# A change to a kernel

A Trainium2 kernel in Tile. Each change is traced through the code before it is run; then its result is given, and at the end why.

## The inputs

From the reference program:

~~~python
D_MODEL = 1024
BATCH = 1
SEQ = 1024
DEPTH = 2
N_CONV_LAYERS = DEPTH // 2
N_ATTN_LAYERS = DEPTH - N_CONV_LAYERS
N_HEADS = 8
HEAD_DIM = D_MODEL // (2 * N_HEADS)
V_HEAD_DIM = 2 * HEAD_DIM
CONV_WIDTH = 31
FFN_CONV_WIDTH = 3
D_FF = ((8 * D_MODEL // 3 + 255) // 256) * 256
N_BUCKETS = 32
MAX_DISTANCE = 128
MAX_EXACT = N_BUCKETS // 2
Q_BLOCK = 128
EPS = 1e-6
kernel_name = "yoco_conformer_diffattn_hybrid"
_drawn_inputs = setup_inputs
def setup_inputs(seed: int = 0) -> dict:
    key = jax.random.key(seed)
    ks = jax.random.split(key, 25)
    f32 = jnp.float32
    def nrm(k, shape, s):
        return jax.random.normal(k, shape, f32) * s
    D, F, H, A, Bn = D_MODEL, D_FF, N_HEADS, N_CONV_LAYERS, N_ATTN_LAYERS
    return {
        "x": nrm(ks[0], (BATCH, SEQ, D), 1.0),
        "c": nrm(ks[1], (BATCH, D), 1.0),
        "mod_w": nrm(ks[2], (DEPTH, D, 6 * D), D ** -0.5),
        "mod_b": nrm(ks[3], (DEPTH, 6 * D), 0.02),
        "norm_g": 1.0 + nrm(ks[4], (DEPTH, 4, D), 0.05),
        "cm_w1": nrm(ks[5], (A, D, 2 * D), D ** -0.5),
        "cm_b1": nrm(ks[6], (A, 2 * D), 0.02),
        "cm_dw": nrm(ks[7], (A, CONV_WIDTH, D), CONV_WIDTH ** -0.5),
        "cm_dwb": nrm(ks[8], (A, D), 0.02),
        "cm_ln_g": 1.0 + nrm(ks[9], (A, D), 0.05),
        "cm_ln_b": nrm(ks[10], (A, D), 0.02),
        "cm_w2": nrm(ks[11], (A, D, D), D ** -0.5),
        "cm_b2": nrm(ks[12], (A, D), 0.02),
        "kv_norm_g": 1.0 + nrm(ks[13], (D,), 0.05),
        "w_k": nrm(ks[14], (D, H * 2 * HEAD_DIM), D ** -0.5),
        "w_v": nrm(ks[15], (D, H * V_HEAD_DIM), D ** -0.5),
        "w_q": nrm(ks[16], (Bn, D, H * 2 * HEAD_DIM), D ** -0.5),
        "lam": nrm(ks[17], (Bn, 4, HEAD_DIM), 0.1),
        "subln_g": 1.0 + nrm(ks[18], (Bn, V_HEAD_DIM), 0.05),
        "w_o": nrm(ks[19], (Bn, H * V_HEAD_DIM, D), (H * V_HEAD_DIM) ** -0.5),
        "rel_bias": nrm(ks[20], (N_BUCKETS, H), 0.5),
        "ffn_w_in": nrm(ks[21], (DEPTH, D, 2 * F), D ** -0.5),
        "ffn_dw": nrm(ks[22], (DEPTH, FFN_CONV_WIDTH, 2 * F), FFN_CONV_WIDTH ** -0.5),
        "ffn_dwb": nrm(ks[23], (DEPTH, 2 * F), 0.02),
        "ffn_w_out": nrm(ks[24], (DEPTH, F, D), F ** -0.5),
    }
def setup_inputs(seed=0):
    import zlib
    import numpy as np
    out = dict(_drawn_inputs(seed))
    spreads = {}
    factors = {'cm_b1': 4.677, 'cm_ln_b': 3.483, 'lam': 3.822, 'ffn_dwb': 3.51}
    for name, (base, spread) in spreads.items():
        noise = np.random.default_rng([zlib.crc32(name.encode()), seed]).standard_normal(out[name].shape)
        drawn = base * np.exp(spread * noise) if base else spread * noise
        out[name] = __import__('jax').numpy.asarray(drawn.astype(out[name].dtype))
    for name, factor in factors.items():
        out[name] = (out[name] * factor).astype(out[name].dtype)
    return out
~~~

## The kernel

This version passes the check below. Parts that the changes do not touch are left out, as marked.

~~~python
import itertools
import math
from contextlib import ExitStack
import numpy as np
import concourse.bass as bass
import concourse.tile as tile
from concourse import mybir
from concourse.masks import make_identity
from concourse._compat import with_exitstack
F32 = mybir.dt.float32
F32R = mybir.dt.float32r
I32 = mybir.dt.int32
# ... lines 13 to 15 left out
P = 128
S = 1024
# ... lines 18 to 21 left out
NH = 8
HD = 64
F = 2816
FC = F // P
# ... lines 26 to 33 left out
NHT = 8
NDG = 2
NXT = 2
NTAP = 3
NSG = 1
TA, TB = 7, 0
P1, P2, P3, P4 = 1, 1, 0.7, 1
BPOS = [6]
BMID = 4
GPOS = 2
XB = 0
SQA, SQB = 0, 8
NCB, CBE = 44, 60
MB = 10
AE, BE = 52, 52
FBN, WOP = 54, 6
ZB0 = 2
GW = 384
PARTS = [(0, 8), (8, 16), (16, 22)]
PARTS_LAST = [(0, 6), (6, 12), (12, 18), (18, 22)]
COLS = {}
NCOL0 = 2 * 6 * 8 + 2 * 4 * 8
_n = 0
for _name, _w in [("modb", 2 * 6 * 8), ("normg", 2 * 4 * 8), ("kvg", 8), ("b1", 16), ("dw", CW * 8),
                  ("dwb", 8), ("lng", 8), ("lnb", 8), ("fdw", 2 * 3 * 44), ("fdwb", 2 * 44), ("subg", 1)]:
# ... lines 59 to 69 stand in the diff
BSRC = {1: (0, 0), 2: (0, 1), 3: (1, 1)}
TSRC = {5: (0, 0), 4: (0, 1), 7: (1, 0), 6: (1, 1)}
ASRC = {1: 0, 7: 1, 2: 2, 4: 3, 5: 4, 6: 5, 3: 6}
def interleave(main, *others):
    state = [[g, n, a, b, 0] for g, n, a, b in others]
    step = 0
    for _ in main:
        step += 1
        for st in state:
            g, n, a, b, done = st
            want = n if step >= b else int(n * max(0, step - a) / (b - a))
            while st[4] < want:
                if next(g, "end") == "end":
                    st[4] = 10 ** 9
                else:
                    st[4] += 1
    for st in state:
        for _ in st[0]:
            pass
def drain(g):
    for _ in g:
        pass
@with_exitstack
def trunk(ctx: ExitStack, tc: tile.TileContext, x, mw, cols, grow, w1, w2, wk, wv, wq, wo, win, wout, relb, onehot, lamr, out):
    nc = tc.nc
    V, A, G, T = nc.vector, nc.scalar, nc.gpsimd, nc.tensor
    dma = nc.sync.dma_start
    PSUM = bass.MemoryType.PSUM
    cst = ctx.enter_context(tc.tile_pool(name="cst", bufs=1))
    dr = ctx.enter_context(tc.tile_pool(name="dr", bufs=1, space=bass.MemoryType.DRAM))
    hT = ctx.enter_context(tc.tile_pool(name="hT", bufs=NHT))
    front = ExitStack()
    fc = front.enter_context(tc.tile_pool(name="fc", bufs=1))
    wp = front.enter_context(tc.tile_pool(name="wp", bufs=NW))
    big = front.enter_context(tc.tile_pool(name="big", bufs=1))
    pu = front.enter_context(tc.tile_pool(name="pu", bufs=2, space=PSUM))
    py = front.enter_context(tc.tile_pool(name="py", bufs=4, space=PSUM))
    pm = front.enter_context(tc.tile_pool(name="pm", bufs=2, space=PSUM))
    uid = [0]
    def nm(s):
        uid[0] += 1
        return f"{s}_{uid[0]}"
# ... lines 112 to 118 left out
        return pool.tile([P, 512], F32, tag=tag, name=nm(name or "P" + tag))
# ... lines 120 to 122 left out
    G.memset(ones, 1.0)
    crow = fc.tile([P, D], F32, name="crow")
    dma(out=crow, in_=grow[1].broadcast_to([P, D]))
    sv0 = cst.tile([P, NCOL0], F32, name="sv0")
    dma(out=sv0, in_=cols[:, 0:NCOL0])
# ... lines 128 to 149 left out
    def wsplit(src, mk=None):
        raw = wp.tile([P, 1024], F32, tag="raw", bufs=NRAW, name=nm("raw"))
        dma(out=raw, in_=src)
        plan["debt"] += plan["pool"]
        e = V
        if plan["debt"] >= 1.0:
            plan["debt"] -= 1.0
            e = G
        if mk is not None:
# ... lines 159 to 172 left out
    def hpair():
        return hT.tile([P, 512], F32R, tag="h", name=nm("hT")), hT.tile([P, 512], F32R, tag="l", name=nm("hT"))
# ... lines 175 to 185 left out
    def tokmm(act, wsrc, nh, evac, rows_in_turn=False, post=None):
# ... lines 187 to 196 left out
        if rows_in_turn:
            ws = [wsplit(wsrc(nh, pr)) for pr in range(n // 2)]
            for t in range(NT):
# ... lines 200 to 202 left out
                if post is not None:
# ... lines 204 to 206 left out
        for pr in range(n // 2):
            w = wsplit(wsrc(nh, pr))
            for f in (2 * pr, 2 * pr + 1):
# ... lines 210 to 214 left out
        if post is not None:
# ... lines 216 to 222 left out
    ALL = slice(0, D)
    def halfcols(nh):
        return slice(nh * 512, (nh + 1) * 512)
# ... lines 226 to 231 left out
    def transposing(xn, res, *outs, keep=None):
        for k in range(KC):
            ps = pbank(pm, "m")
            for t in range(NT):
                T.transpose(ps[:, t * P:(t + 1) * P], xn[t][:, k * P:(k + 1) * P], ident)
            for r, (mk, scale, shift) in zip(res, outs):
                hf = s2('hf')
                if shift is None:
                    A.activation(hf, ps, AF.Copy, scale=scale[:, k:k + 1])
                else:
                    A.activation(hf, ps, AF.Identity, bias=shift[:, k:k + 1], scale=scale[:, k:k + 1])
                if keep is not None:
                    dma(out=keep[k // 2][:, (k % 2) * 512:(k % 2 + 1) * 512], in_=hf)
                hi, lo = mk()
                V.tensor_copy(hi, hf)
                V.tensor_tensor(out=lo, in0=hf, in1=hi.bitcast(F32), op=ALU.subtract)
                r.append((hi, lo))
            yield
    def transposed(xn, mk, scale, shift):
        res = []
        drain(transposing(xn, [res], (mk, scale, shift)))
# ... lines 253 to 264 left out
    def load_late(y, src):
        xt = s4()
        G.tensor_copy(xt[0:1, 0:1], y[0:1, 0:1])
        dma(out=xt, in_=src)
# ... lines 269 to 288 left out
        dma(out=raw, in_=mw[l, v, k])
# ... lines 290 to 301 left out
    def mod_scale(l, v, g, r):
        yield from mod_col(l, v, r)
        mod_gain(l, g, r)
    def gate_row(l, v, g, r, gdr=None):
        m = sm(8)
        yield from mod_col(l, v, m)
        V.tensor_tensor(out=m, in0=m, in1=col("normg", (l * 4 + g) * 8, 8), op=ALU.mult)
        if gdr is None:
            gdr = dr.tile([1, D], F32, name=nm("gdr"))
        dma(out=gdr[0].rearrange("(k p) -> p k", p=P), in_=m)
        if r is not None:
            dma(out=r, in_=gdr.broadcast_to([P, D]))
# ... lines 314 to 317 left out
    def chain(*gs):
        for g in gs:
            yield from g
    xd = [[dr.tile([P, D], F32, name=f"xd{i}_{t}") for t in range(2 * NT)] for i in range(3)]
    def ffn(l, half, hT, y, gn, ss2, parts=PARTS, last=None):
        def wsrc(part):
            return lambda nh, pr: wout[l, nh, (part[0] // 2) + pr]
        for ip, part in enumerate(parts):
            gts = []
            for i in range(*part):
                ts = []
                for ch in (i, i + FC):
                    ps = pbank(pu, "u")
                    featmm(ps, [wsplit(win[l, ch])], hT)
# ... lines 332 to 352 left out
            for nh in range(2):
                def evac(t, nh, ps):
                    sl = slice(nh * 512, (nh + 1) * 512)
# ... lines 356 to 359 left out
                def post(t, nh):
                    gated(y, t, nh, gn, ss2, G if last and nh == 1 else None)
# ... lines 362 to 364 left out
                yield from tokmm(gts, wsrc(part), nh, evac, last is not None and nh == 1 and end, post if end else None)
    def alongside(f, g):
# ... lines 367 to 372 left out
        drain(g)
    ENDSETS = [[0, 1], [2, 3]]
    def glu(cv, half, c, psa, psg):
# ... lines 376 to 378 left out
        if half == 0:
            G.memset(u[:, 0:HIST], 0.0)
# ... lines 381 to 386 left out
    def conv(cv, c, u, res, csum, ntap, pool, tag):
# ... lines 388 to 402 left out
        if c == 1:
            G.tensor_tensor(out=csum, in0=res[0], in1=acc, op=ALU.add)
        elif c > 1:
            G.tensor_tensor(out=csum, in0=csum, in1=acc, op=ALU.add)
        yield
    def lnorm_stats(cs_, csum, npool, out):
# ... lines 409 to 411 left out
        for k in range(KC):
            V.scalar_tensor_tensor(out=cs_[k], in0=psm, scalar=-1.0 / D, in1=cs_[k], op0=ALU.mult, op1=ALU.add)
            if k < npool:
                sq = csum if k == 0 else s2()
                A.activation(sq, cs_[k], AF.Square)
                if k > 0:
                    G.tensor_tensor(out=csum, in0=csum, in1=sq, op=ALU.add)
# ... lines 419 to 431 left out
    def lnorm_silu(cs_, y, mk, res, pool=()):
        for k in range(KC):
            (G if k in pool else V).tensor_tensor(out=cs_[k], in0=cs_[k], in1=y, op=ALU.mult)
# ... lines 435 to 441 left out
    s_m0, sh_m0, s_f0, sh_f0, s_m1, sh_m1, s_f1, sh_f1 = [c8(f"mod{n}") for n in range(8)]
# ... lines 443 to 457 left out
    cv_open = ExitStack()
    cv = cv_open.enter_context(tc.tile_pool(name="cv", bufs=1))
# ... lines 460 to 472 left out
    trA = transposing(load_x(0), [hTs[0]], (hpair, s_m0, sh_m0))
# ... lines 474 to 497 left out
    for c in range(KC):
# ... lines 499 to 503 left out
        if mm is not None:
            nxt.append(glu(cv, 0, c + 2, *mm))
        drain(g)
        if c == XB:
            drain(transposing(load_x(1), [hTs[1]], (gpair, s_m0, sh_m0)))
# ... lines 509 to 512 left out
    dma(out=b2, in_=grow[0].broadcast_to([P, D]))
    def w2_half(half, zs, between=(), also=iter(())):
# ... lines 515 to 520 left out
        for nh in range(2):
            for _ in tokmm(zs, lambda nh, pr: w2[nh, pr], nh, evac, post=post):
# ... lines 523 to 525 left out
            if nh == 0:
                drain(between)
        return residual(y, ss2, half, lambda t: x[t], lambda t: xd[0][t])
    rA = []
    drain(lnorm_stats(cA, sumA, SQA, rA))
    zA = []
    drain(lnorm_silu(cA, rA[0], hpair, zA, (2, 5, 7)))
    w1_b(BMID)
    drain(gate_row(0, 2, 1, gn_m0))
    xn = w2_half(0, zA, chain(mod_scale(0, 4, 2, s_f0), mod_col(0, 3, sh_f0)))
    w1_b(8)
    hA = transposed(xn, hpair, s_f0, sh_f0)
    cB, rB = [], []
    sumB = cv.tile([P, 512], F32, tag='csum', name='sumB')
    def conv_b():
        for c in range(KC):
            yield from conv(cv, c, us[c], cB, sumB, TB, pm, "m")
        yield from lnorm_stats(cB, sumB, SQB, rB)
    yA, ssA = ytiles("yf"), sm(8)
    f = ffn(0, 0, hA, yA, gn_f0, ssA)
    interleave(itertools.islice(f, 60), (conv_b(), NCB, 0, CBE),
               (chain(gate_row(0, 5, 3, gn_f0), mod_scale(1, 1, 0, s_m1), mod_col(1, 0, sh_m1)), 24, MB, 60))
    zB = []
    alongside(f, lnorm_silu(cB, rB[0], gpair, zB))
    xnA = residual(yA, ssA, 0, lambda t: xd[0][t], lambda t: xd[1][t])
    qd = [[dr.tile([P, 2, 512], F32, name=f"qd{h}_{half}") for half in range(2)] for h in range(NH)]
    kd = [dr.tile([P, 2, S], F32, name=f"kd{h}") for h in range(NH)]
    vd = [dr.tile([NT, P, 2, D], F32, name=f"vd{half}") for half in range(2)]
    od = [[dr.tile([P, 512], F32, name=f"od{h}_{half}") for half in range(2)] for h in range(NH)]
    rbt = cst.tile([P, NH], F32, name="rbt")
    G.memset(rbt, 0.0)
    G.memset(rbt[32:64, :], NEG)
    dma(out=rbt[0:32, :], in_=relb)
    zcol = cst.tile([P, 1], F32, name="zcol")
    G.memset(zcol, 0.0)
    gd = []
    def strips():
        oh = s4()
        dma(out=oh[:, 0:GW], in_=onehot)
        for h in range(NH):
# ... lines 566 to 568 left out
            T.matmul(ps[:, 0:GW], lhsT=lh[:, 0:P], rhs=oh[:, 0:GW], start=True, stop=True)
            st = s2()
            V.tensor_copy(st[:, 0:GW], ps[:, 0:GW])
            V.tensor_scalar(st[:, 0:GW], st[:, 0:GW], st[:, 0:1], None, op0=ALU.subtract)
            g = dr.tile([P * GW], F32, name=f"gd{h}")
            dma(out=g.rearrange("(p w) -> p w", w=GW), in_=st[:, 0:GW])
            gd.append(g)
            yield
    def qkv(half, hq, hkv, also_q=iter(()), also_v=iter(())):
        def stored(ps, scale, dst):
            hl = big.tile([P, 1024], F32R, tag="yf", bufs=4, name=nm("hl"))
            hi, lo = hl[:, 0:512], hl[:, 512:1024]
            if scale is None:
                A.copy(hi, ps)
                V.tensor_tensor(out=lo, in0=ps, in1=hi.bitcast(F32), op=ALU.subtract)
            else:
                A.activation(hi, ps, AF.Copy, scale=scale)
                V.scalar_tensor_tensor(out=lo, in0=ps, scalar=scale, in1=hi.bitcast(F32), op0=ALU.mult, op1=ALU.subtract)
            dma(out=dst, in_=hl.bitcast(F32).rearrange("p (l t) -> p l t", l=2))
        for h in range(NH):
            next(also_q, None)
            ps = pbank(pu, "u")
            featmm(ps, [wsplit(wq[h])], hq)
            stored(ps, 0.125, qd[h][half])
        for h in range(NH):
            ps = pbank(pu, "u")
            featmm(ps, [wsplit(wk[h])], hkv)
            stored(ps, None, kd[h][:, :, half * 512:(half + 1) * 512])
        def evac(t, nh, ps):
            sl = slice(nh * 512, (nh + 1) * 512)
            stored(ps, None, vd[half][t][:, :, sl])
        for nh in range(2):
            for _ in tokmm(hkv, lambda nh, pr: wv[nh, pr], nh, evac):
                next(also_v, None)
        drain(also_v)
    def two_heads(xn):
        res = [], []
        return transposing(xn, res, (hpair, s_m1, sh_m1), (gpair, col("kvg", 0, 8), None)), *res
    trA, hqA, hkvA = two_heads(xnA)
    hB_in = w2_half(1, zB, also=trA)
    cv_open.close()
    plan['pool'] = P2
    hB = []
    qkv(0, hqA, hkvA, strips(), transposing(hB_in, [hB], (hpair, s_f0, sh_f0)))
    lmt = s4()
    dma(out=lmt[:, 0:256], in_=lamr.broadcast_to([P, 256]))
# ... lines 615 to 620 left out
    V.tensor_reduce(l2, prod[:, 0:128].rearrange("p (a d) -> p a d", a=2), AX.X, ALU.add)
# ... lines 622 to 624 left out
    def attn(at, half, ssq):
        nkb_all = (half + 1) * NT
        pend = []
        for h in range(NH):
            K = at.tile([P, 2, 512], F32R, tag="K", name=nm("K"))
            Vh = [at.tile([P, NT, P], F32R, tag=f"V{hl}", name=nm("V")) for hl in range(2)]
            BT = at.tile([P, 256], F32, tag="BT", name=nm("BT"))
            for hl in range(2):
                dma(out=K.bitcast(F32)[hl * 64:(hl + 1) * 64], in_=kd[h][:, hl, 0:512].rearrange("(c d) t -> d c t", c=2))
                dma(out=Vh[hl].bitcast(F32), in_=vd[0][:, :, hl, h * P:(h + 1) * P].rearrange("k p e -> p k e"))
            skew = gd[h][P - 1:P - 1 + P * (GW - 1)].rearrange("(p w) -> p w", w=GW - 1)
            dma(out=BT, in_=skew[:, 0:256])
            for pr in range(2):
                at_a = []
                Q = at.tile([P, 2, 2, 256], F32R, tag="Q", name=nm("Q"))
                for hl in range(2):
                    for dup in range(2):
                        dma(out=Q.bitcast(F32)[dup * 64:(dup + 1) * 64, :, hl, :],
                            in_=qd[h][half][:, hl, pr * 256:(pr + 1) * 256].rearrange("(c d) t -> d c t", c=2))
                for tq in range(2):
                    if tq == 1 and pend:
                        pend.pop()()
                    tl = 2 * pr + tq
# ... lines 648 to 659 left out
                    for c in range(2):
# ... lines 661 to 663 left out
                        for a, b in segs:
                            ps = pbank(pm, "m", "Psc")
                            for hl in range(2):
                                T.matmul(ps[:, 0:b - a], lhsT=Q[:, c, hl, tq * P:(tq + 1) * P], rhs=K[:, c, a:b],
# ... lines 668 to 682 left out
                        V.tensor_reduce(mx[:, c:c + 1], mxc[:, 0:nm_], AX.X, ALU.max, negate=True)
# ... lines 684 to 692 left out
                nkb = half * NT + 2 * pr + 2
                po = pbank(pm, "m", "Pav")
                for g0 in range(0, nkb, 4):
                    g1 = min(g0 + 4, nkb)
                    ah = at.tile([P, 4, 256], F32R, tag="ah", name=nm("ah"))
                    al = at.tile([P, 4, 256], F32R, tag="al", name=nm("al"))
                    for tq in range(2):
                        ge = min(g1, nkb - 1 + tq)
                        n = ge - g0
                        sl = slice(tq * P, (tq + 1) * P)
# ... lines 703 to 708 left out
                        if ge < g1:
                            G.memset(ah.bitcast(F32)[:, n:n + 1, sl], 0.0)
                            G.memset(al.bitcast(F32)[:, n:n + 1, sl], 0.0)
# ... lines 712 to 716 left out
                o = at.tile([P, 256], F32, tag='o', name=nm('o'))
                A.copy(o, po[:, 0:256])
                dma(out=od[h][half][:, pr * 256:(pr + 1) * 256], in_=o)
                sq = at.tile([P, 256], F32, tag='sq', name=nm('sq'))
                A.activation(sq, po[:, 0:256], AF.Square)
                def sums(h=h, pr=pr, sq=sq):
# ... lines 723 to 726 left out
                    i = h * NT + 2 * pr
# ... lines 728 to 733 left out
    def wo_norm(ssq):
        V.tensor_scalar(ssq, ssq, 1.0 / (2 * HD), EPS, op0=ALU.mult, op1=ALU.add)
# ... lines 736 to 739 left out
    def wo_pre(half, yn, mk, act):
        for h in range(NH):
            if h % 2 == 0:
                o2 = big.tile([P, 1024], F32, tag="ym", bufs=4, name=nm("o2"))
                for i in range(2):
                    dma(out=o2[:, i * 512:(i + 1) * 512], in_=od[h + i][half])
            o = o2[:, (h % 2) * 512:(h % 2 + 1) * 512]
            dg = s2("dg")
            diagonals(dg, yn[:, h * NT:(h + 1) * NT])
            ps = pbank(pm, "m")
            T.matmul(ps, lhsT=ones, rhs=dg, start=True, stop=True)
            V.scalar_tensor_tensor(out=o, in0=o, scalar=subg, in1=ps, op0=ALU.mult, op1=ALU.mult)
            hi, lo = mk()
            split(hi, lo, o)
            act.append((hi, lo))
            yield
    def wo_half(half, act, gn, also=iter(())):
        y, ss2 = ytiles("ym"), sm(8)
        def evac(t, nh, ps):
            A.copy(y[t][:, halfcols(nh)], ps)
        def post(t, nh):
            gated(y, t, nh, gn, ss2)
        for nh in range(2):
            for _ in tokmm(act, lambda nh, pr: wo[nh, pr], nh, evac, post=post):
                if nh == 1:
                    next(also, None)
                    next(also, None)
        drain(also)
# ... lines 768 to 774 stand in the diff
    def blocks(t):
        return t.rearrange("p (k two j) -> p two k j", two=2, j=P)
    def sums_t(j, u, v, st):
        dma(out=u, in_=wout[1, 0, j])
        dma(out=v, in_=wout[1, 1, j])
        yield
        u0, u1, v0, v1 = u[:, 0:512], u[:, 512:1024], v[:, 0:512], v[:, 512:1024]
        for o, a, b in ((u0, v0, u0), (v0, v1, v0), (v1, v1, u0), (u1, u1, v1)):
            G.tensor_tensor(out=o, in0=a, in1=b, op=ALU.subtract)
            yield
        st(ftd[j][0], u)
        st(ftd[j][1], v)
# ... lines 787 to 792 stand in the diff
        yield
        G.tensor_tensor(out=y0, in0=x0, in1=y0, op=ALU.subtract)
        yield
# ... lines 796 to 805 stand in the diff
        held = []
        def st(out, in_):
            held.append((out, in_))
        def flush(n):
            while len(held) > n:
                o, i = held.pop(0)
                dma(out=o, in_=i)
        for j in js:
            g = sums_t(j, p4(), p4(), st)
            next(g)
            flush(0)
            yield
            yield from g
        for q in qs:
            x = p4()
            dma(out=x, in_=win[1, q])
            g = sums_s(q, x, p4(), pre_.tile([P, 512], F32, tag="p2", bufs=NPRE // 2, name=nm("p2")), st)
            next(g)
            flush(0)
# ... lines 825 to 831 stand in the diff
    gn_m1 = grow_tile()
    plan['pool'] = P3
# ... lines 834 to 849 stand in the diff
    ab = att.enter_context(tc.tile_pool(name="ab", bufs=1, reuse_waits="tile"))
    psc = att.enter_context(tc.tile_pool(name="psc", bufs=2, space=PSUM, reuse_waits="tile"))
    ptr = att.enter_context(tc.tile_pool(name="ptr", bufs=1, space=PSUM, reuse_waits="tile"))
    pav = att.enter_context(tc.tile_pool(name="pav", bufs=1, space=PSUM, reuse_waits="tile"))
    pf = att.enter_context(tc.tile_pool(name="pf", bufs=1, space=PSUM, reuse_waits="tile"))
# ... lines 855 to 861 stand in the diff
    def wpair():
        return w2k("wh", F32R), w2k("wl", F32R)
    def opair():
        return [opool[0].tile([P, 512], F32R, tag="o", bufs=NHS, name=nm("op")) for _ in range(2)]
    def bsm(n):
        return back.tile([P, n], F32, tag=f"sm{n}", bufs=6, name=nm("sm"))
    def bank(name="P"):
        return bpool[0].tile([P, 512], F32, tag="b", bufs=8, name=nm(name))
    def bnewton(v, n):
        y, t = bsm(n), bsm(n)
        return newton(v, y, t)
    def brms(ss, n):
        V.tensor_scalar(ss, ss, 1.0 / D, EPS, op0=ALU.mult, op1=ALU.add)
        return bnewton(ss, n)
    bplan = {"pool": 0.0, "debt": 0.0}
    def eng():
        bplan["debt"] += bplan["pool"]
        if bplan["debt"] >= 1.0:
            bplan["debt"] -= 1.0
            return G
        return V
    def split_by(hi, lo, src, e):
        A.copy(hi, src)
        e.tensor_tensor(out=lo, in0=src, in1=hi.bitcast(F32), op=ALU.subtract)
    def loaded(src, mk, e=None):
        r = b2k("raw")
        dma(out=r, in_=src)
        pr = mk()
        split_by(*pr, r, e or eng())
        return pr
    def bsquare(src, acc):
        junk = back.tile([P, 1024], mybir.dt.bfloat16, tag="s", bufs=NSS, name=nm("junk"))
        A.activation(junk[:, 0:src.shape[1]], src, AF.Square, accum_out=acc)
    H = {p: [] for p in range(1, 8)}
    H[1], H[2] = hA[0::2], hA[1::2]
    v4 = lambda t: t.rearrange("p (k j) -> p k j", j=P)
    fdx = [dr.tile([P, D], F32, name=f"fdx{q}") for q in range(FC)]
    class First:
        def __init__(self):
            self.u, self.pairs, self.raws = 0, {}, {}
        def load(self, q):
            if q < FC:
                x = b4k("rx")
                dma(out=x, in_=win[1, q])
                self.raws[q] = x
        def prep(self, q, e=None):
            if q >= FC:
                return
            x = self.raws[q]
            for i in range(2):
                hi, lo = wpair()
                src = blocks(x)[:, i]
                split_by(v4(hi), v4(lo), src, e or G)
# ... lines 915 to 921 stand in the diff
            self.u += 1
            if q >= FC:
                return
            if i == 0:
                self.ps, self.x = mk(), b4k("X")
            hi, lo = self.pairs.pop((q, i))
            ps = self.ps
            for j in range(4):
                ah, al = H[1 + i][j]
                w, v = hi[:, j * P:(j + 1) * P], lo[:, j * P:(j + 1) * P]
                T.matmul(ps, lhsT=w, rhs=ah, start=(i == 0 and j == 0), stop=False, skip_group_check=True)
                T.matmul(ps, lhsT=w, rhs=al, start=False, stop=False, skip_group_check=True)
                T.matmul(ps, lhsT=v, rhs=ah, start=False, stop=(j == 3), skip_group_check=True)
            A.copy(self.x[:, (1 - i) * 512:(2 - i) * 512], ps)
            if i == 1:
                store(fdx[q], self.x)
    first = First()
    bg = []
    waiting = []
    now = [None]
    def store(out, in_, steps=1):
        if now[0] is None:
            dma(out=out, in_=in_)
        else:
            waiting.append((now[0] + steps, out, in_))
    def stores(step):
        now[0] = step
        due = [w for w in waiting if step is None or w[0] <= step]
        waiting[:] = [w for w in waiting if step is not None and w[0] > step]
        for _, o, i in due:
            dma(out=o, in_=i)
    def tick(n=1):
        for _ in range(n):
            while bg and next(bg[0], "end") == "end":
                bg.pop(0)
    NTL = NH * NT
# ... lines 958 to 983 stand in the diff
            for half in range(2):
                dma(out=Vh[hl].bitcast(F32)[:, half * NT:(half + 1) * NT, :],
                    in_=vd[half][:, :, hl, h * P:(h + 1) * P].rearrange("k p e -> p k e"))
        VV[h] = Vh
    def scores(i, c):
        h, tl = divmod(i, NT)
        n = (NT + tl + 1) * P
        K, Q = KQ[h]
        ps = psc.tile([P, 1024], F32, tag="sc", name=nm("Psc"))
        for a, b in ((0, 512), (512, max(n, 768))):
            for hl in range(2):
                T.matmul(ps[:, a:b], lhsT=Q[c][:, hl * 512 + tl * P:hl * 512 + (tl + 1) * P], rhs=K[c][:, a:b],
                         start=(hl == 0), stop=(hl == 1))
        SC[i, c] = ps
    def maxima(i):
        h, tl = divmod(i, NT)
        n = (NT + tl + 1) * P
        mx = bsm(2)
        for c in range(2):
            p = ab.tile([P, 1024], F32, tag=f"p{c}", bufs=4 - 2 * c, name=nm("p"))
            V.tensor_tensor_reduce(out=p[:, 0:n], in0=SC.pop((i, c))[:, 0:n], in1=BW[h % 2][:, 1024 - n:1024], scale=-1.0,
                                   scalar=3e38, op0=ALU.add, op1=ALU.min, accum_out=mx[:, c:c + 1])
            PT[i, c] = p
        MX[i] = mx, bsm(1)
    def exps(i):
        n = (NT + i % NT + 1) * P
        mx, r1 = MX[i]
        for c in range(2):
            p = PT[i, c]
            A.activation(p[:, 0:n], p[:, 0:n], AF.Exp, bias=mx[:, c:c + 1], scale=-1.0,
                         accum_out=r0[:, i:i + 1] if c == 0 else r1)
    def difference(i):
        n = (NT + i % NT + 1) * P
        mx, r1 = MX.pop(i)
        V.reciprocal(r1, r1)
        V.scalar_tensor_tensor(out=r1, in0=r0[:, i:i + 1], scalar=neglam, in1=r1, op0=ALU.mult, op1=ALU.mult)
        p, p1 = PT[i, 0], PT.pop((i, 1))
        V.scalar_tensor_tensor(out=p[:, 0:n], in0=p1[:, 0:n], scalar=r1, in1=p[:, 0:n], op0=ALU.mult, op1=ALU.add)
    def turned(i):
        h, tl = divmod(i, NT)
        pr, tq = divmod(tl, 2)
        ah, al = AV[pr]
        nb = NT + tl + 1
        pt = ptr.tile([P, 1024], F32, tag="tr", name=nm("Ptr"))
        p = PT.pop((i, 0))
        for kb in range(nb):
            T.transpose(pt[:, kb * P:(kb + 1) * P], p[:, kb * P:(kb + 1) * P], ident)
        A.copy(ah[:, 0:nb, tq * P:(tq + 1) * P], v4(pt[:, 0:nb * P]))
        TR[i] = pt
    def turned_lo(i):
        h, tl = divmod(i, NT)
        pr, tq = divmod(tl, 2)
        nb = NT + tl + 1
        ah, al = AV[pr]
        sl = slice(tq * P, (tq + 1) * P)
        V.tensor_tensor(out=al[:, 0:nb, sl], in0=v4(TR.pop(i)[:, 0:nb * P]), in1=ah.bitcast(F32)[:, 0:nb, sl], op=ALU.subtract)
    def values(h, pr):
        ah, al = AV[pr]
        nkb = NT + 2 * pr + 2
        po = pav.tile([P, 512], F32, tag="av", name=nm("Pav"))
        Vh = VV[h]
        for kb in range(nkb):
            T.matmul(po[:, 0:256], lhsT=Vh[0][:, kb, :], rhs=ah[:, kb, :], start=(kb == 0), stop=False, skip_group_check=True)
            T.matmul(po[:, 0:256], lhsT=Vh[0][:, kb, :], rhs=al[:, kb, :], start=False, stop=False, skip_group_check=True)
# ... lines 1048 to 1054 stand in the diff
    def squares(po, sq):
        for t in range(2):
            T.matmul(po[:, 256 + t:257 + t], lhsT=sq[:, t * P:(t + 1) * P], rhs=ones[:, 0:1], start=True, stop=True,
                     skip_group_check=True)
    def fbank():
        return pf.tile([P, 512], F32, tag="f", name=nm("Pf"))
    def more(i):
        if i < 4 or i > 32 or i % 2 == 1:
            one_more(fbank)
        tick(2)
    def one_more(mk):
        first.unit(mk)
        if first.u % 2 == 0:
            q = first.u // 2
            if q < FC:
                first.load(q + 1)
                first.prep(q)
# ... lines 1072 to 1078 stand in the diff
    first.load(1)
    first.prep(0)
    bg.append(first.sums(0))
    pairs = {}
    for i in range(NTL + 5):
        if i % NT == 1 and i // NT + 1 < NH:
            load_kq(i // NT + 1)
        if i % NT == 0 and i < NTL:
            load_v(i // NT)
        stores(i)
        if i < NTL:
            maxima(i)
        if 0 <= i - 2 < NTL:
            turned(i - 2)
        if i < NTL:
            exps(i)
        if i + 1 < NTL:
            scores(i + 1, 0)
            scores(i + 1, 1)
        t = i - 3
        if i % 2 == 0 and 0 <= t < NTL:
            pairs[t] = values(t // NT, (t % NT) // 2)
        if t - 1 in pairs:
            squares(*pairs[t - 1])
        more(i)
        if 0 <= i - 2 < NTL:
            turned_lo(i - 2)
        if 0 <= i - 1 < NTL:
            difference(i - 1)
        if t - 1 in pairs:
            V.tensor_copy(ss[:, t - 2:t], pairs.pop(t - 1)[0][:, 256:258])
    stores(None)
    v = bsm(NTL)
    V.scalar_tensor_tensor(out=v, in0=r0, scalar=2.0 * HD * EPS, in1=r0, op0=ALU.mult, op1=ALU.mult)
    V.tensor_tensor(out=v, in0=ss, in1=v, op=ALU.add)
# ... lines 1114 to 1119 stand in the diff
    def row_pair(src):
        res = []
        for nh in range(2):
            t = w2k("gn")
            dma(out=t, in_=src[:, nh * 512:(nh + 1) * 512].broadcast_to([P, 512]))
            res.append(t)
        return res
    def bresidual(y, ts, ss2, n2, xin, xout, norm=True):
        n = len(ts)
        ss = bsm(n)
        V.tensor_tensor(out=ss, in0=ss2[:, ts[0]:ts[0] + n], in1=ss2[:, n2 + ts[0]:n2 + ts[0] + n], op=ALU.add)
        r = brms(ss, n)
        yield
        s1 = bsm(n)
        for i, t in enumerate(ts):
            for nh in range(2):
                xt = b2k("xt")
                dma(out=xt, in_=xin(t)[:, halfcols(nh)])
                a = y[t][:, halfcols(nh)]
                V.scalar_tensor_tensor(out=a, in0=a, scalar=r[:, i:i + 1], in1=xt, op0=ALU.mult, op1=ALU.add)
                if not norm:
                    dma(out=xout(t)[:, halfcols(nh)], in_=a)
            if norm:
                dma(out=xout(t), in_=y[t])
                bsquare(y[t], s1[:, i:i + 1])
# ... lines 1145 to 1150 left out
    gn = b4k("gn")
    dma(out=gn, in_=gd_m1.broadcast_to([P, D]))
    act = []
    def wo_act():
        h = len(act)
        o, dg = b2k("o"), b2k("dg")
        dma(out=o, in_=od[h][1])
# ... lines 1158 to 1163 left out
    y, ss2 = [b4k("y") for _ in range(NT)], bsm(8)
    def wo_weights(nh, pr):
        raw = b4k("wo")
        dma(out=raw, in_=wo[nh, pr])
        res = [wpair(), wpair()]
        for i in range(2):
            split_by(*res[i], raw[:, i * 512:(i + 1) * 512], G if i else V)
# ... lines 1171 to 1185 left out
    for nh in range(2):
        ps = [bank("Py") for _ in range(NT)]
        for pr in range(4 if nh == 0 else 2):
            w = wo_weights(nh, pr)
            for f in range(2):
                if len(act) < NH:
                    wo_act()
                for t in range(NT):
                    wo_mm(ps, t, 2 * pr + f, w[f])
# ... lines 1195 to 1198 left out
    w = [wo_weights(1, pr) for pr in (2, 3)]
# ... lines 1200 to 1206 left out
    for ts in ((0, 1), (2, 3)):
        one_more(bank)
        one_more(bank)
        drain(bresidual(y, ts, ss2, NT, lambda t: xd[1][NT + t], lambda t: xd[2][NT + t]))
    def bsub(o, a, b, e=None):
        (e or V).tensor_tensor(out=o, in0=a, in1=b, op=ALU.subtract)
    for kp in range(4):
        z = b4k("Z")
        dma(out=z, in_=hfd[kp])
        z1, z2 = z[:, 0:512], z[:, 512:1024]
        zz = [b2k("zz"), b2k("zz")]
        for two in range(2):
            k = 2 * kp + two
            ps = bank("Pt")
            for t in range(NT):
                T.transpose(ps[:, t * P:(t + 1) * P], y[t][:, k * P:(k + 1) * P], ident)
            A.activation(zz[two], ps, AF.Identity, bias=sh_f1[:, k:k + 1], scale=s_f1[:, k:k + 1])
        def put(i, src):
            pr = opair()
            split_by(*pr, src, V)
            H[i].append(pr)
        bsub(z1, zz[0], z1)
        bsub(zz[0], zz[1], zz[0])
        put(3, zz[1])
        bsub(zz[1], zz[1], z1)
        put(6, zz[1])
        bsub(z2, z2, zz[1])
        put(5, z1)
        put(7, zz[0])
        put(4, z2)
        for _ in range(3):
            one_more(bank)
        tick(2)
    while first.u < 2 * FC:
        one_more(bank)
    while bg:
        tick()
    fad = [[dr.tile([P, D], F32, name=f"fad{j}_{i}") for i in range(2)]
           + [dr.tile([P, 512], F32, name=f"fad{j}_{i}") for i in range(2, 5)] for j in range(FC // 2)]
    def prep_s(g0, g1, dst):
        dma(out=dst[0][:, 0:512], in_=g0[:, 0:512])
        dma(out=dst[1], in_=g1)
        a, b = b2k("S"), b2k("S")
        G.tensor_tensor(out=a, in0=g0[:, 512:1024], in1=g1[:, 512:1024], op=ALU.add)
        yield
        bsub(b, a, g0[:, 0:512], G)
        yield
        bsub(g0[:, 512:1024], g0[:, 0:512], g0[:, 512:1024], G)
        dma(out=dst[0][:, 512:1024], in_=g0[:, 512:1024])
        yield
        c = b2k("S")
        bsub(c, g1[:, 0:512], b, G)
        for i, t in enumerate((a, b, c)):
            dma(out=dst[2 + i], in_=t)
    G0 = {}
    def ffn_done(q, X, Y):
        ts = []
        for ch, src in ((q, X), (q + FC, Y)):
            w = [col("fdw", (3 + j) * 44 + ch) for j in range(3)]
            t = b4k("tap")
            A.activation(t, src, AF.Identity, bias=col("fdwb", 44 + ch), scale=w[2])
            yield
            V.scalar_tensor_tensor(out=t[:, 1:], in0=src[:, 0:1023], scalar=w[1], in1=t[:, 1:], op0=ALU.mult, op1=ALU.add)
            yield
            V.scalar_tensor_tensor(out=t[:, 2:], in0=src[:, 0:1022], scalar=w[0], in1=t[:, 2:], op0=ALU.mult, op1=ALU.add)
            yield
            ts.append(t)
        tg, tv = ts
        A.activation(tg, tg, AF.Silu)
        yield
        V.tensor_tensor(out=tv, in0=tg, in1=tv, op=ALU.mult)
        yield
        if q % 2 == 0:
            G0[q] = tv
        else:
            yield from prep_s(G0.pop(q - 1), tv, fad[q // 2])
    steps = [(q + d, p) for q in range(FC + 1) for d, p in ((0, 6), (-1, 4), (0, 5), (0, 7), (0, 3)) if 0 <= q + d < FC]
    srcs, prs, outs, banks = {}, {}, {}, {}
    made = 0
# ... lines 1286 to 1294 stand in the diff
            outs[q] = [x, None]
        hi, lo = wpair()
        split_by(v4(hi), v4(lo), srcs[q][p], V)
        prs[q, p] = hi, lo
    for at_, (q, p) in enumerate(steps):
        while made < min(at_ + 1 + LA, len(steps)):
            fprep(*steps[made])
            made += 1
        hi, lo = prs.pop((q, p))
        X, Y = outs[q]
        if p == 6:
            banks[q, 0] = bank("Pf")
            Y = outs[q][1] = b4k("Y")
        elif p == 7:
            banks[q, 1] = bank("Pg")
        ps = banks[q, p in (7, 4)]
        for j in range(4):
            ah, al = H[p][j]
            w, v = hi[:, j * P:(j + 1) * P], lo[:, j * P:(j + 1) * P]
            T.matmul(ps, lhsT=w, rhs=ah, start=(p in (6, 7) and j == 0), stop=False, skip_group_check=True)
            T.matmul(ps, lhsT=w, rhs=al, start=False, stop=False, skip_group_check=True)
            T.matmul(ps, lhsT=v, rhs=ah, start=False, stop=(j == 3), skip_group_check=True)
        Y0, Y1 = Y[:, 0:512], Y[:, 512:1024]
        if p == 6:
            V.tensor_tensor(out=Y0, in0=ps, in1=X[:, 512:1024], op=ALU.add)
        elif p == 5:
            V.tensor_tensor(out=Y1, in0=ps, in1=X[:, 512:1024], op=ALU.add)
        elif p == 3:
            V.tensor_tensor(out=X[:, 512:1024], in0=ps, in1=X[:, 512:1024], op=ALU.add)
        elif p == 7:
            V.tensor_tensor(out=Y1, in0=ps, in1=Y1, op=ALU.add)
        else:
            V.tensor_tensor(out=Y0, in0=ps, in1=Y0, op=ALU.add)
            bg.append(ffn_done(q, X, Y))
# ... lines 1329 to 1338 left out
    def pre(t, nh):
# ... lines 1340 to 1343 left out
    def fin(t, nh):
        bg.append(pre(t, nh))
# ... lines 1346 to 1352 left out
    n, late = FC // 2, 6
# ... lines 1354 to 1371 left out
    def tevac(p, t, ps):
        o, a, f = EV[p]
        if a is None:
# ... lines 1375 to 1377 left out
        if f is not None:
# ... lines 1379 to 1381 left out
    for p in TOK:
# ... lines 1383 to 1386 left out
        for j in range(jm):
            if (p, j) == (TOK[0], n - 1 - LAT):
                while bg:
                    tick()
                gn = row_pair(gd_f1)
                y += [b4k("y") for _ in range(8)]
# ... lines 1393 to 1409 left out
def _tables():
    d = 255 - np.arange(GW)
# ... lines 1412 to 1415 left out
    oh = np.zeros((P, GW), np.float32)
    oh[bucket[d >= 0], np.arange(GW)[d >= 0]] = 1.0
# ... lines 1418 to 1422 left out
def kernel(**inputs):
    import concourse.bacc as _bacc
    from concourse.bass_utils import run_bass_kernel_spmd as _run
# ... lines 1426 to 1437 left out
    arrays = {
# ... lines 1439 to 1448 left out
        "win": np.stack([feat(w) for w in i["ffn_w_in"]]),
# ... lines 1450 to 1461 left out
    return r.results[0]["out_0_dram"].reshape(1, S, D)
~~~

## The check

Each version is built for the chip and then run in the instruction-level simulator with its race detector on. The run must end, and the outputs must be finite and agree with the reference within bounds. A version can fail by a data race, a semaphore race, a deadlock, NaN or inf, wrong values, a read of memory that it has not written, or a refusal by the build. The simulator fills memory that was never written with NaN and refuses most reads of bytes that still belong to an earlier tile. Tile gives a tile its slot at its first write; tiles of one tag take their slots in the order in which the code first writes them, while other ready work may be reordered; a deadlock over slots is found when the kernel is built. The race detector takes semaphore waits and drains, with what follows from them, as order. Queue order serves between TensorE's matmuls and transposes, except in the row-tile case below; on another engine it does not order a compute instruction's write after an earlier compute instruction's read, whatever the distance. It also counts as data races, when nothing orders them, two engines on one PSUM bank and 32-partition quadrant, reads included; two matmuls from different row tiles of one tiling mode into one bank and quadrant; and two Pool instructions in which different Q7 cores both read or both write the same 16 partitions, the cores being counted from each operand's start partition. A wait on an engine's compute instruction covers its earlier compute instructions. Most reads of SBUF or PSUM bytes last written under another tensor's name are refused, padding included.

## Change 1, to the kernel above

~~~diff
--- before.py
+++ after.py
@@ -59,11 +59,12 @@
     COLS[_name] = _n
     _n += _w
 NCOL = _n
-NWS, NSS, NQ, NHS = 12, 6, 13, 40
+NWS, NSS, NQ, NKQ, NHS = 12, 6, 5, 8, 40
 LA = 5
 LAT = 4
 NPRE = 4
 QS = 10
+LIVE = range(1, FC, 2)
 TOK = (1, 6, 2, 5, 3, 7, 4)
 BANK = {1: 0, 2: 0, 6: 1, 5: 2, 3: 2, 7: 3, 4: 3}
 OPEN = (1, 6, 5, 7)
@@ -768,7 +769,8 @@
         return residual(y, ss2, half, lambda t: xd[1][t], lambda t: xd[2][t])
     subg = cst.tile([P, 1], F32, name="subg")
     V.tensor_scalar(subg, col("subg"), 1.0 - LINIT, None, op0=ALU.mult)
-    at = front.enter_context(tc.tile_pool(name="at", bufs=1))
+    first_half = front.enter_context(ExitStack())
+    at = first_half.enter_context(tc.tile_pool(name="at", bufs=1))
     ftd = [[dr.tile([P, D], F32, name=f"ftd{j}_{i}") for i in range(2)] for j in range(FC // 2)]
     sxd, syd = [[dr.tile([P, D], F32, name=f"{n}{q}") for q in range(FC)] for n in ("sxd", "syd")]
     s1d = [dr.tile([P, 512], F32, name=f"s1d{q}") for q in range(FC)]
@@ -787,6 +789,12 @@
     def sums_s(q, x, y, s, st):
         dma(out=y, in_=win[1, q + FC])
         yield
+        yield from four_sums(x, y, s)
+        st(sxd[q], x)
+        st(syd[q], y)
+        st(s1d[q], s)
+        yield
+    def four_sums(x, y, s):
         (x0, x1), (y0, y1) = [[blocks(t)[:, i] for i in range(2)] for t in (x, y)]
         s_ = s.rearrange("p (k j) -> p k j", j=P)
         G.tensor_tensor(out=s_, in0=y0, in1=y1, op=ALU.add)
@@ -796,10 +804,6 @@
         G.tensor_tensor(out=x0, in0=s_, in1=x0, op=ALU.subtract)
         yield
         G.tensor_tensor(out=x1, in0=x1, in1=x0, op=ALU.subtract)
-        st(sxd[q], x)
-        st(syd[q], y)
-        st(s1d[q], s)
-        yield
     def front_sums(js, qs):
         def p4():
             return pre_.tile([P, 1024], F32, tag="p4", bufs=NPRE, name=nm("p4"))
@@ -825,7 +829,8 @@
             yield
             yield from g
         flush(0)
-    pre_ = front.enter_context(tc.tile_pool(name="pre", bufs=1))
+    fq = [q for q in range(QS, FC) if q not in LIVE]
+    pre_ = first_half.enter_context(tc.tile_pool(name="pre", bufs=1))
     gd_m1, gd_f1 = [dr.tile([1, D], F32, name=f"gdrow{n}") for n in range(2)]
     yB, ssB = ytiles("yf"), sm(8)
     ssqA = at.tile([P, NH * NT], F32, tag="ssq", name="ssqA")
@@ -834,16 +839,40 @@
     f = ffn(0, 1, hB, yB, gn_f0, ssB)
     interleave(itertools.islice(f, 60), (attn(at, 0, ssqA), NAT, 0, AE),
                (chain(gate_row(1, 2, 1, gn_m1, gd_m1), mod_scale(1, 4, 2, s_f1), mod_col(1, 3, sh_f1),
-                       gate_row(1, 5, 3, None, gd_f1)), 32, 0, 60), (front_sums(range(FC // 2), range(QS, FC)), 5 * (FC // 2) + 6 * (FC - QS), 0, 60))
+                       gate_row(1, 5, 3, None, gd_f1)), 32, 0, 60), (front_sums(range(FC // 2), fq), 5 * (FC // 2) + 6 * len(fq), 0, 60))
     ynA = wo_norm(ssqA)
     actA = []
     alongside(f, wo_pre(0, ynA, gpair, actA))
     xnB = residual(yB, ssB, 1, lambda t: xd[0][t], lambda t: xd[1][t])
     trB, hqB, hkvB = two_heads(xnB)
     xnA = wo_half(0, actA, gn_m1, trB)
+    first_half.close()
+    kqp = ctx.enter_context(tc.tile_pool(name="kqp", bufs=1, side="right", reuse_waits="tile"))
+    strips_ = ctx.enter_context(ExitStack())
+    bwp = strips_.enter_context(tc.tile_pool(name="bwp", bufs=1, side="right", reuse_waits="tile"))
+    KQ = {}
+    BW = [bwp.tile([P, 1024], F32, name=f"BW{i}") for i in range(2)]
+    for b in BW:
+        G.memset(b[:, 0:768], 0.0)
+    def kq_tile():
+        return kqp.tile([P, 1024], F32R, tag="kq", bufs=NKQ, name=nm("kq"))
+    def load_kq(h):
+        K = [kq_tile(), kq_tile()]
+        Q = [kq_tile(), kq_tile()]
+        for c in range(2):
+            rows = slice(c * HD, (c + 1) * HD)
+            for i in range(2):
+                dma(out=Q[c].bitcast(F32)[i * HD:(i + 1) * HD, :], in_=qd[h][1][rows].rearrange("p l t -> p (l t)"))
+                dma(out=K[c].bitcast(F32)[i * HD:(i + 1) * HD, :], in_=kd[h][rows, i, :])
+        skew = gd[h][P - 1:P - 1 + P * (GW - 1)].rearrange("(p w) -> p w", w=GW - 1)
+        dma(out=BW[h % 2][:, 768:1024], in_=skew[:, 0:256])
+        KQ[h] = K, Q
+    def then_kq(g):
+        load_kq(0)
+        yield from g
     hA = []
     hfd = [dr.tile([P, D], F32, name=f"hfd{j}") for j in range(4)]
-    qkv(1, hqB, hkvB, also_v=transposing(xnA, [hA], (hpair, s_f1, sh_f1), keep=hfd))
+    qkv(1, hqB, hkvB, also_v=then_kq(transposing(xnA, [hA], (hpair, s_f1, sh_f1), keep=hfd)))
     front.close()
     back = ctx.enter_context(tc.tile_pool(name="back", bufs=1, reuse_waits="tile"))
     att = ExitStack()
@@ -855,7 +884,12 @@
     opool, bpool = [None], [None]
     def b2k(name="s"):
         return back.tile([P, 512], F32, tag="s", bufs=NSS, name=nm(name))
+    nq = [None]
     def b4k(name="q", dt=F32):
+        if nq[0] is not None:
+            nq[0] += 1
+            if nq[0] % (NQ + NKQ) >= NQ:
+                return kqp.tile([P, 1024], dt, tag="kq", bufs=NKQ, name=nm(name))
         return back.tile([P, 1024], dt, tag="q", bufs=NQ, name=nm(name))
     def w2k(name="w", dt=F32):
         return back.tile([P, 512], dt, tag="w", bufs=NWS, name=nm(name))
@@ -915,7 +949,7 @@
                 self.pairs[q, i] = hi, lo
         def sums(self, q):
             x = self.raws.pop(q)
-            if q < QS:
+            if q < QS and q not in LIVE:
                 yield from sums_s(q, x, b4k("ry"), b2k("S"), lambda o, i: store(o, i, 2))
         def unit(self, mk):
             q, i = divmod(self.u, 2)
@@ -958,26 +992,12 @@
     r0 = ab.tile([P, NTL], F32, name="r0")
     subs = back.tile([P, 1], F32, name="subs")
     V.tensor_scalar(subs, subg, math.sqrt(2.0 * HD), None, op0=ALU.mult)
-    BW = [ab.tile([P, 1024], F32, name=f"BW{i}") for i in range(2)]
-    for b in BW:
-        G.memset(b[:, 0:768], 0.0)
-    KQ, VV, SC, PT, MX, TR = {}, {}, {}, {}, {}, {}
+    VV, SC, PT, MX, TR = {}, {}, {}, {}, {}
     AV = [[ab.tile([P, 6 + 2 * pr, 256], F32R, name=f"a{k}{pr}") for k in range(2)] for pr in range(2)]
     for pr in range(2):
         for a in AV[pr]:
             G.memset(a.bitcast(F32)[:, 5 + 2 * pr, 0:P], 0.0)
     ss = ab.tile([P, NTL], F32, name="ss")
-    def load_kq(h):
-        K = [b4k("K", F32R), b4k("K", F32R)]
-        Q = [b4k("Q", F32R), b4k("Q", F32R)]
-        for c in range(2):
-            rows = slice(c * HD, (c + 1) * HD)
-            for i in range(2):
-                dma(out=Q[c].bitcast(F32)[i * HD:(i + 1) * HD, :], in_=qd[h][1][rows].rearrange("p l t -> p (l t)"))
-                dma(out=K[c].bitcast(F32)[i * HD:(i + 1) * HD, :], in_=kd[h][rows, i, :])
-        skew = gd[h][P - 1:P - 1 + P * (GW - 1)].rearrange("(p w) -> p w", w=GW - 1)
-        dma(out=BW[h % 2][:, 768:1024], in_=skew[:, 0:256])
-        KQ[h] = K, Q
     def load_v(h):
         Vh = [ab.tile([P, 8, P], F32R, tag=f"V{hl}", bufs=2, name=nm("V")) for hl in range(2)]
         for hl in range(2):
@@ -1048,7 +1068,7 @@
             T.matmul(po[:, 0:256], lhsT=Vh[1][:, kb, :], rhs=ah[:, kb, :], start=False, stop=(kb == nkb - 1), skip_group_check=True)
         o = b2k("o")
         A.copy(o[:, 0:256], po[:, 0:256])
-        store(od[h][1][:, pr * 256:(pr + 1) * 256], o[:, 0:256])
+        store(od[h][1][:, pr * 256:(pr + 1) * 256], o[:, 0:256], 2)
         sq = b2k("sq")
         A.activation(sq[:, 0:256], po[:, 0:256], AF.Square)
         return po, sq
@@ -1072,7 +1092,6 @@
                 bg.append(first.sums(q))
     inorder = tc.manual_schedule()
     inorder.__enter__()
-    load_kq(0)
     first.load(0)
     scores(0, 0)
     scores(0, 1)
@@ -1114,6 +1133,8 @@
     yn = bnewton(v, NTL)
     inorder.__exit__(None, None, None)
     att.close()
+    strips_.close()
+    nq[0] = NQ - 1
     opool[0] = ctx.enter_context(tc.tile_pool(name="op", bufs=1, reuse_waits="tile"))
     bpool[0] = ctx.enter_context(tc.tile_pool(name="bp", bufs=1, space=PSUM, reuse_waits="tile"))
     bplan["pool"] = 0.4
@@ -1286,9 +1307,14 @@
     def fprep(q, p):
         if p == 6:
             X, Y, S = b4k("sx"), b4k("sy"), b2k("S1")
-            dma(out=X, in_=sxd[q])
-            dma(out=S, in_=s1d[q])
-            dma(out=Y, in_=syd[q])
+            if q in LIVE:
+                dma(out=Y, in_=win[1, q + FC])
+                dma(out=X, in_=win[1, q])
+                drain(four_sums(X, Y, S))
+            else:
+                dma(out=X, in_=sxd[q])
+                dma(out=S, in_=s1d[q])
+                dma(out=Y, in_=syd[q])
             srcs[q] = {6: blocks(X)[:, 0], 3: blocks(X)[:, 1], 7: blocks(Y)[:, 0], 4: blocks(Y)[:, 1], 5: v4(S)}
             x = b4k("X")
             dma(out=x, in_=fdx[q])
~~~

### Trace

**Step 1. The hunks in order.**
- Constants: NQ goes 13 to 5, NKQ=8 is new, and LIVE = 1,3,…,21.
- `at` and `pre` move into `first_half`, closed before qkv(1).
- `sums_s` is split; `four_sums` holds the four Pool operations.
- `front_sums` covers fq = 10,12,…,20.
- `kqp` (8 × 4 KiB, right side) and `bwp` (2 × 4 KiB) open early. `load_kq(0)` moves into qkv(1).
- `b4k` alternates between tags "q" and "kq" once `nq` is set; before that it is "q" only.
- `First.sums` skips odd q. The `od` store waits two steps instead of one.
- `strips_.close()` and `nq[0] = NQ - 1` follow the attention loop.
- `fprep` computes the sums itself for odd q.

**Step 2. Do the four sums keep their values and their generator shape?** Order is s = y0+y1, y0 = x0−y0, x0 = s−x0, x1 = x1−x0, as before; y1 stays raw. `sums_s` still stops five times: after the load of y, after s, after y0, after x0, and after x1 with the three `st` calls. The sixth `next` ends it. In `fprep`, X, Y and S are all written (two loads, one Pool add) before `srcs` views them. The Pool operands are all in SBUF. Values hold.

**Step 3. Is every even q stored before it is read?** q = 0,2,4,6,8 come from `if q < QS and q not in LIVE`; 10,…,20 come from `fq`. Odd q never read `sxd`, `syd` or `s1d`. The sets meet without a gap.

**Step 4. Does `load_kq(0)` read finished DRAM?** `then_kq` runs on the first `next(also_v, None)`, inside the V loop, after both loops of `stored(...)` for `qd[h][1]` and `kd[h]`. Tile orders these DRAM accesses. Each of `Q[c]` and `K[c]` is written on both 64-partition halves. BW columns 0:768 are memset and 768:1024 loaded. The bytes are owned.

**Step 5. Space in qkv(1).** The new right side takes 40 KiB. Printed tiles of `at`: K 4, V 2+2, BT 1, Q 4, ah and al 8, o and sq 2, so 23 KiB, and `ssq` 128 bytes more. `pre` gives 4×4 + 2×2 = 20 KiB. At least 43 KiB go and 40 come. In the back part 52 KiB become 20+32, and BW moves from `ab` to `bwp`, freed before `op`. No growth shows.

**Step 6. Are eight "kq" slots enough in the attention loop?** Head 0 takes four, head 1 four at i=1. Head 2 at i=9 needs head 0's, last read by scores(7) at i=6. That closes, and BW alternates the same way.

**Step 7. Are five "q" slots enough there?** With `nq[0]` None, every rx, ry and X takes tag "q", and the section is `tc.manual_schedule()`, named `inorder`. Trips by hand:
- Before the loop: rx0, rx1; prep(0); bg = [sums(0)].
- i=0: unit writes X0; the two ticks load ry0 and form s. Live: rx0, rx1, X0, ry0.
- i=1: X0 is completed, its store due at step 2. load(2) writes rx2. Live: five. prep(1) reads rx1 for the last time, since sums(1) is now empty. Ticks: y0, x0.
- i=2: `stores(2)` sends X0. The unit writes X1. Tick: x1, and `store(o, i, 2)` puts rx0 and ry0 at step 4. The second tick ends sums(0) and sums(1). Live: rx0, ry0, rx2, X1.
- i=3: X1 is completed, store due at step 4. load(3) writes rx3. Live: rx0, ry0, rx2, X1, rx3, which is five. prep(2), then `bg.append(first.sums(2))`. The first tick runs `dma(out=y, in_=win[1, q + FC])` for ry2: a sixth tile.

**Step 8. Can any of the five be released while ry2 waits?** ry2's load stands on the sync queue.
- rx0, ry0 and X1 are released by stores issued in `stores(4)`, on that same queue behind ry2's load.
- rx2 is released after sums(2), whose first Pool add reads ry2.
- rx3 is released by prep(3) at i=7, where `A.copy(hi, src)` on ScalarE reads it. Ahead of that copy on ScalarE, at i=5, stands `A.copy(self.x[...], ps)` for X2, which itself needs a "q" slot.

All five are closed in a ring, if each engine keeps the code's order.

**Step 9. Does that count contradict the version that passes?** There at i=2 the tag held K/Q of two heads (8), rx0, ry0, rx1, rx2 and X1: 13 of 13, and sums(1) then asked for ry1. What let it go on was head 0's K and Q in the same tag: they fall free after scores(7) at i=6. TensorE reaches that without the blocked queue. Its two `psc` slots come from maxima(6). That needs difference(4), which needs exps(4), ahead of the X2 copy on ScalarE. turned(4) needs only the ah copy of turned(3), also ahead. So the older version stalled and recovered on four borrowed slots. The change puts K and Q under another tag and takes that escape away. Skipping the odd sums drops rx1 and ry1, which delays the overflow by one trip but does not prevent it.

**Step 10. Remaining places.** Tag "s" at i=4 holds S0, o and sq of six slots; one more step for `o` adds at most one pair. After the loop `b4k` deals eight to "kq" and five to "q" in turn. Late code takes `y += [b4k("y") for _ in range(8)]`, which may fill "kq" whole while later tiles are dealt to it; the users are in lines left out, so this stays open. Pool closing on the right is last-in first-out: `bwp` over `kqp`.

**Step 11. Weighing.** No value fault, unwritten read or space fault was found. The first thing met is the slot ring over tag "q" at i=3, which the build would find as a deadlock. It rests on the manual section holding the sync queue to code order. Forecast: deadlock at build, with a pass possible if the store loads may be moved ahead.

Verdict before the run: it deadlocks (chance of passing: 30 in 100).

### Result

The version deadlocked.

~~~text
DeadlockException: Deadlock detected!
Tile ry_2502_13293 (needed by I-13295, InstDMACopy from kernel.py::790) is waiting for a slot of tag 'q' of pool 'back' (bufs=5); all of that tag's slots are held by X_2489_13225, rx_2446_13074, rx_2476_13183, rx_2497_13283, ry_2464_13135.
If the tiles on a line above must be live at the same time, raise bufs= for their tag or give some of them another tag.
  line 1485, in kernel: with tile.TileContext(nc) as tc:
~~~

## Trying a fix

Steps 7 and 8 found it: ry_2502 is ry2; its five holders are X1 (X_2489), rx0 (rx_2446), rx2 (rx_2476), rx3 (rx_2497), ry0 (ry_2464). Sending the sums' stores one step after they are formed puts rx0's and ry0's release ahead of ry2's load.

~~~diff
--- before.py
+++ after.py
@@ -951,5 +951,5 @@
             x = self.raws.pop(q)
             if q < QS and q not in LIVE:
-                yield from sums_s(q, x, b4k("ry"), b2k("S"), lambda o, i: store(o, i, 2))
+                yield from sums_s(q, x, b4k("ry"), b2k("S"), store)
         def unit(self, mk):
             q, i = divmod(self.u, 2)
~~~

The stores queued at i=2 go out in `stores(3)`, before ry2's load. In code order tag "q" then peaks at five, at i=1, and holds four at i=3 and i=5. No space is added. The open risk is after the loop: the alternating deal of `b4k` can fill one tag while the other has room, and the eight late `y` tiles meet users in left-out lines. Chance of passing: 73 in 100.

The patched version passed the check.

The pass confirms that a slot of tag "q" is free when ry2 loads, and that no later place in the build or the run failed; nothing was run on a chip. The patch cures the fault: the same sums and stores remain, with rx0 and ry0 released a trip earlier. It gives up one step of slack between Pool's last sum and its stores, and leaves tag "q" with no spare slot at i=1.

## Why change 1 failed

The rule comes from the message: a tile waits for a slot of its tag, and all are held. In the manual section a release standing behind the waiting load on its own queue cannot come.

Before the change K and Q shared the tag of 13: head 0's four came free after scores(3), issued in trip i=2 before sums(1) asked for ry1. The change moves them to "kq".

On a chip. The build stops while the instructions are being ordered, so no program exists and nothing reaches a chip.

The trace in hindsight. Steps 7 and 8 decided it: the trips run by hand give the holders and the waiter, and the ring that keeps them.

Step 9 is false in "turned(4) needs only the ah copy of turned(3)": `ptr` has one slot, so it also needs turned_lo(3), and its input needs difference(4). Both stand in trip i=5. Steps 6 and 9 also name the wrong trips: `xd` holds 2 * `NT` tiles of 128 rows for 1024 tokens, so `NT` is 4, head 0's K and Q are last read by scores(3) at i=2, not by scores(7) at i=6, and head 2 is loaded at i=5, not i=9. The escape therefore needs none of the chain through maxima(6), and its conclusion survives.

Step 10 counts S0 beside `o` and `sq` at i=4, but `stores(4)` sends S0 before `o` is written; S2 is the live one, and the total is the same.

Step 11 rested on a guess about the manual section; the result agrees with queues held to code order. Step 10's doubt over late "kq" tiles rested on left-out lines; the patched version keeps that alternation unchanged and passes.

To carry over. When a shared slot tag is split in a manually scheduled loop, recount the live tiles trip by trip for each new tag, including tiles whose delayed stores stand behind the next load on one queue. Check whether the tiles moved away were the ones whose release freed the old tag.
